# A change to a kernel

A Trainium2 kernel in raw Bass. Each change is traced through the code before it is run; then its result is given, and at the end why.

## The inputs

From the reference program:

~~~python
D_MODEL = 1024
BATCH = 1
SEQ = 2048
DEPTH = 1
DEC_BATCH = 8
DEC_SEQ = 1
PAST_LEN = 8192
PAGE_SIZE = 128
MIX_WIDTH = D_MODEL
ATT_WIDTH = MIX_WIDTH // 2
SSM_WIDTH = MIX_WIDTH - ATT_WIDTH
HEAD_DIM = 64
N_ATT_HEADS = ATT_WIDTH // HEAD_DIM
SSM_GROUP_CH = 16
N_SSM_GROUPS = SSM_WIDTH // SSM_GROUP_CH
SSM_STATE = 64
IN_WIDTH = 3 * ATT_WIDTH + SSM_WIDTH
D_FF = 2816
CONV_W = 3
Q_BLOCK = 128
RMS_EPS = 1e-6
DT_MIN = 1e-3
DT_MAX = 1e-1
SB_BIAS_INIT = -6.0
kernel_name = "hymba_stickbreak_s5_convffn_step"
~~~

The reference program's inputs, by name, type and shape:

~~~text
x_prompt: float32 [1, 2048, 1024]
x_sample: float32 [8, 1, 1024]
cache_k: float32 [1, 640, 128, 8, 64]
cache_v: float32 [1, 640, 128, 8, 64]
state_ssm_re: float32 [1, 8, 32, 64]
state_ssm_im: float32 [1, 8, 32, 64]
state_ffn_conv: float32 [1, 8, 2, 2816]
page_table: int32 [8, 64]
g_pre_mix: float32 [1, 1024]
w_in: float32 [1, 1024, 2048]
sb_bias: float32 [1, 8]
g_att_out: float32 [1, 512]
lam_re: float32 [1, 32, 64]
lam_im: float32 [1, 32, 64]
log_dt: float32 [1, 32]
b_re: float32 [1, 32, 64, 16]
b_im: float32 [1, 32, 64, 16]
c_re: float32 [1, 32, 16, 64]
c_im: float32 [1, 32, 16, 64]
d_skip: float32 [1, 32, 16]
w_glu: float32 [1, 512, 512]
g_ssm_out: float32 [1, 512]
w_out: float32 [1, 1024, 1024]
g_post_mix: float32 [1, 1024]
g_pre_ffn: float32 [1, 1024]
w_gate: float32 [1, 1024, 2816]
w_up: float32 [1, 1024, 2816]
conv_w: float32 [1, 3, 2816]
conv_b: float32 [1, 2816]
w_down: float32 [1, 2816, 1024]
g_post_ffn: float32 [1, 1024]
~~~

## The kernel

This version passes the check below. Parts that the changes do not touch are left out, as marked.

~~~python
import math
from contextlib import ExitStack
import concourse.bass as bass
from concourse import mybir
F32 = mybir.dt.float32
F32R = mybir.dt.float32r
I32 = mybir.dt.int32
ALU = mybir.AluOpType
ACT = mybir.ActivationFunctionType
AX = mybir.AxisListType
P = 128
D = 1024
KD = D // P
# ... lines 14 to 24 left out
FT = FF // P
# ... lines 26 to 38 left out
KH = KD // 2
OPS = 7
K1, K6, K2, K7, K5, K4, K3 = range(OPS)
# ... lines 42 to 56 left out
    def sem(self, name):
        self.signals.append(self.nc.alloc_semaphore(name=f"{self.name}_{name}"))
        return self.signals[-1]
# ... lines 60 to 83 left out
def project_qku(nc, A, keep, xh, xl):
    with ExitStack() as ctx:
# ... lines 86 to 105 left out
        normed, turned, gained, x_hi, x_lo = (m.sem(n) for n in ("normed", "turned", "gained", "x_hi", "x_lo"))
# ... lines 107 to 136 left out
        with nc.Block() as block:
# ... lines 138 to 194 left out
            def _(act):
# ... lines 196 to 201 left out
                def high(t):
                    _, n, cols = place(t)
                    act.wait_ge(gained, t + 1)
                    act.activation(tokens(xh, t * P, n), xg[:, t % 2, :, 0:n], ACT.Copy).then_inc(x_hi, 1)
# ... lines 206 to 284 left out
            def _(dve):
# ... lines 286 to 298 left out
                def low(t):
                    _, n, cols = place(t)
                    dve.wait_ge(x_hi, t + 1)
                    dve.tensor_tensor(tokens(xl, t * P, n), xg[:, t % 2, :, 0:n], tokens(xh, t * P, n).bitcast(F32), ALU.subtract
                                      ).then_inc(x_lo, 1)
                def split(x, i):
                    dve.wait_ge(w_hi[x], i + 1)
                    dve.tensor_tensor(wl[x][:], w[x][:], wh[x][:].bitcast(F32), ALU.subtract).then_inc(w_lo[x], 1)
# ... lines 307 to 471 left out
def project_v(nc, A, keep, xh, xl, pre):
    with ExitStack() as ctx:
# ... lines 474 to 492 left out
        with nc.Block() as block:
# ... lines 494 to 547 left out
            def _(dve):
                for k in range(KD):
                    dve.wait_ge(w_hi, k + 1)
                    dve.tensor_tensor(wvl[:, k, :], wv[:, k % WS, :], wvh[:, k, :].bitcast(F32), ALU.subtract).then_inc(w_lo, 1)
# ... lines 552 to 560 left out
                def cmul(out_re, out_im, a_re, a_im, b_re, b_im, t0, t1, t2, t3):
# ... lines 562 to 565 left out
                    free(tt(out_re, t0, t1, ALU.subtract))
# ... lines 567 to 623 left out
                chain(tt(s(13), s(10), s(11), ALU.subtract))
# ... lines 625 to 630 left out
                def over_steps(out, x, y, px, py, n, op, negate):
# ... lines 632 to 638 left out
                    if negate:
                        chain(stt(out, tmp[:, 0, 0:size], -1.0, tmp[:, 1, 0:size], ALU.mult, ALU.subtract))
# ... lines 641 to 643 left out
                for z in range(2):
# ... lines 645 to 647 left out
                    over_steps(flat(0), cT[:, 0, pa], cT[:, 1, pa], powers[0], powers[1], n, ALU.subtract, False)
# ... lines 649 to 672 left out
                chain(tt(low_x[:, 0:size], flat[0], flat[1], ALU.subtract))
# ... lines 674 to 703 left out
def stage_ssm(nc, A, keep, pre):
    with ExitStack() as ctx:
# ... lines 706 to 741 left out
        with nc.Block() as block:
# ... lines 743 to 798 left out
            def _(dve):
# ... lines 800 to 808 left out
                def cmul(out_re, out_im, a_re, a_im, b_re, b_im, t0, t1, t2, t3):
# ... lines 810 to 813 left out
                    free(tt(out_re, t0, t1, ALU.subtract))
# ... lines 815 to 842 left out
                for a in range(PAIRS):
                    dve.wait_ge(rotated, 2 * a + 2)
                    tt(r_(a, 0), r_(a, 0), r_(a, 3), ALU.add).then_inc(scan_steps, 1)
                    tt(r_(a, 1), r_(a, 1), r_(a, 2), ALU.subtract).then_inc(scan_steps, 1)
# ... lines 847 to 861 left out
                    tt(Hs[:, 0, a, 1:NC + 1], r_(a, 4), r_(a, 3), ALU.subtract).then_inc(h_ready, 1)
# ... lines 863 to 877 left out
            def _(pe):
# ... lines 879 to 951 left out
                for n in range(8):
                    if n >= 2 and n % 2 == 0:
                        pe.wait_ge(fin_copied, 2 + n // 2)
                    elif n >= 2:
# ... lines 956 to 970 left out
def stage_attention(nc, A, keep):
# ... lines 972 to 982 left out
    with ExitStack() as ctx:
        m = Stage(nc, ctx, "att")
        ident = keep["ident"]
        NX, NW, NZ = 4, 4, 5
# ... lines 987 to 991 left out
        X = m.sb("X", [P, NX, CH])
# ... lines 993 to 1071 left out
        with nc.Block() as block:
            @block.sync
            def _(sp):
# ... lines 1075 to 1091 left out
                def load_pages(which, place, sem, row, n, free):
# ... lines 1093 to 1097 left out
                    if free is not None:
# ... lines 1099 to 1119 left out
                def round_(b, first, last):
# ... lines 1121 to 1125 left out
                    for n in range(NKK):
# ... lines 1127 to 1129 left out
                        elif not last:
# ... lines 1131 to 1158 left out
            def _(pool):
# ... lines 1160 to 1177 left out
                def sums_round(b):
                    for u in range(NU):
                        o, x = cols(u), X[:, u % NX, :]
# ... lines 1181 to 1194 left out
            def _(act):
# ... lines 1196 to 1223 left out
                def round_(b, steps, first, last, rest):
                    for s in steps:
# ... lines 1226 to 1228 left out
                        if not rest:
                            x = X[:, s % NX, cols(s):]
                            act.wait_ge(z_ready, b * NU + s + 1)
                            if not first or s >= NX:
                                act.wait_ge(logw_ready, units_to(b, s, NX, first))
                                act.wait_ge(s_part, b * SUMS[-1] + (SUMS[s - NX] if s >= NX else SUMS[NU + s - NX] - SUMS[-1]))
# ... lines 1235 to 1238 left out
                        if u is not None:
# ... lines 1240 to 1244 left out
                        if u is not None and U[u][1] == 0:
# ... lines 1246 to 1251 left out
                        if u is not None and U[u][1] == 0:
# ... lines 1253 to 1270 left out
            def _(dve):
# ... lines 1272 to 1276 left out
                for n in range(BP - 1):
                    dve.wait_ge(bias_rounded, n + 1)
                    tt(bias_left[:], (bias_left if n else bias_all)[:], bias_part[:, n, :].bitcast(F32), ALU.subtract).then_inc(bias_cut, 1)
# ... lines 1280 to 1302 left out
                def split(b, c):
# ... lines 1304 to 1306 left out
                    tt(qlb[0:HD, cs], qf[0:HD, i, :], qhh[0:HD, cs].bitcast(F32), ALU.subtract).then_inc(qk_lo, 1)
                    tt(khl[low, cs], kf[low, i, :], khl[low, cs].bitcast(F32), ALU.subtract).then_inc(qk_lo, 1)
# ... lines 1309 to 1316 left out
                def round_(b, steps, first, last, rest):
                    for s in steps:
# ... lines 1319 to 1321 left out
                        def softplus():
                            r, u = behind(b, s, 1, first, rest)
                            if u is None:
                                return
                            x, z = X[:, u % NX, cols(u):], bank[:, u % NZ, cols(u):]
# ... lines 1327 to 1333 left out
                        if u is not None and U[u][1] == 0:
# ... lines 1335 to 1389 left out
            def _(pe):
# ... lines 1391 to 1422 left out
                def round_(b, steps, first, last_head, rest):
                    for s in steps:
# ... lines 1425 to 1442 left out
                        if u is not None:
# ... lines 1444 to 1446 left out
                            last = pe.matmul(bank[:, u % NZ, o:], negtri[:], X[:, u % NX, o:], start=False, stop=True,
# ... lines 1448 to 1455 left out
                        if u is not None and u % 2 == 1:
# ... lines 1457 to 1488 left out
def ffn_ahead(nc, ctx, bank):
    m = Stage(nc, ctx, "ahead")
    with ExitStack() as rounded:
        mr = Stage(nc, rounded, "rounded")
        wf_r = mr.far("wf", [P, 2, 4, KH, P], F32R)
        S_r = mr.far("S", [P, 2, KH, P], F32R)
        wop = mr.far("wop", [P, OPS, 2, KH, P], F32R)
    wf = m.far("wf", [P, 2, 4, KH, P])
    S = m.far("S", [P, 2, KH, P])
    wop_raw = m.far("wop_raw", [P, OPS, 2, KH, P])
# ... lines 1499 to 1506 left out
def x_piece(A, b, n):
    k, q = n // KH, n % KH
    sums = {K5: 0, K4: 1, K7: 2, K6: 3}
    if k in sums:
        row = ((b * 4 + sums[k]) * KH + q) * P
        return A["xsum"][row:row + P, :]
    row, o = (q if k == K1 else KH + q) * P, (2 * b + (k == K3)) * CH
    return A["xnT"][row:row + P, o:o + CH]
def weight_part(early, k, s):
    wf, S = early["wf"], early["S"]
    return {K1: wf[:, s, A11], K6: S[:, 1], K2: wf[:, s, A12], K7: wf[:, s, A21], K5: S[:, 0], K4: wf[:, s, A22], K3: wf[:, s, A12]}[k]
def weight_sums(pool, early, s, n, which):
    wf, S, w_sum, tt = early["wf"], early["S"], early["w_sum"], pool.tensor_tensor
    for j in which:
# ... lines 1521 to 1524 left out
        elif j == 1:
            tt(S[:, 1], S[:, 0], wf[:, s, A11], ALU.subtract).then_inc(w_sum, 1)
        elif j == 2:
            tt(wf[:, s, A21], wf[:, s, A11], wf[:, s, A21], ALU.subtract).then_inc(w_sum, 1)
        else:
            tt(wf[:, s, A12], wf[:, s, A12], S[:, 1], ALU.subtract).then_inc(w_sum, 1)
def stage_mix(nc, A, keep, ahead):
    bank = Stage(nc, ahead, "tail").ps("bank", [P, 8, CH])
    with ExitStack() as outer:
# ... lines 1534 to 1537 left out
        with ExitStack() as ctx:
# ... lines 1539 to 1553 left out
            with nc.Block() as block:
# ... lines 1555 to 1629 left out
                def _(dve):
                    def z_low(tc):
                        o, n = chunk(tc)
                        dve.wait_ge(z_hi, tc)
                        dve.tensor_tensor(zl[:, tc % 2, :, 0:n], zT[:, :, o:o + n], zh[:, tc % 2, :, 0:n].bitcast(F32), ALU.subtract
                                          ).then_inc(z_lo, 1)
                    for k in range(QT):
                        dve.wait_ge(wg_hi, k + 1)
                        dve.tensor_tensor(wgl[:, k, :], wg[:, k, :], wgh[:, k, :].bitcast(F32), ALU.subtract).then_inc(wg_lo, 1)
                        dve.wait_ge(z0_hi, k + 1)
                        dve.tensor_tensor(zl[:, 0, k, :], zT[:, k, 0:CH], zh[:, 0, k, :].bitcast(F32), ALU.subtract).then_inc(z0_lo, 1)
                    i = 0
                    for tc in range(NCH + 1):
# ... lines 1643 to 1645 left out
                        for co in range(QT):
# ... lines 1647 to 1659 left out
                            if tc < NCH and co % 2 == 1:
                                k = i // 2
                                dve.wait_ge(wo_hi, k + 1)
                                dve.tensor_tensor(wol[:, k, :], wo[:, k % 2, :], woh[:, k, :].bitcast(F32), ALU.subtract).then_inc(wo_lo, 1)
                            i += 1
                    dve.wait_ge(wo_lo, KD)
        early = ffn_ahead(nc, ahead, bank)
        with ExitStack() as ctx:
# ... lines 1668 to 1685 left out
            older, newer = m.sb("older", [P, KD, P]), m.sb("newer", [P, 2, KH, P])
# ... lines 1687 to 1707 left out
            newer_of = lambda t: rowbuf[:, 1, :].rearrange("p (r k n) -> p r k n", r=2, k=KH) if t == LASTP else newer
# ... lines 1709 to 1721 left out
            with nc.Block() as block:
                @block.sync
                def _(sp):
# ... lines 1725 to 1760 left out
                    def load_older(t):
# ... lines 1762 to 1765 left out
                        elif i:
# ... lines 1767 to 1845 left out
                def _(act):
# ... lines 1847 to 1855 left out
                    def ffn_split_w(k):
                        if k in (K1, K2, K4):
                            act.wait_ge(w_loaded[1 if k == K4 else 0][0], 16)
                        else:
                            act.wait_ge(early["w_sum"], {K5: 1, K6: 2, K7: 3, K3: 4}[k])
# ... lines 1861 to 1864 left out
                    def tile(t, s):
# ... lines 1866 to 1871 left out
                        if now(t, W_AT + 1):
                            for k in (K7, K5, K4, K3):
# ... lines 1874 to 1892 left out
                def _(dve):
                    stt, tt = dve.scalar_tensor_tensor, dve.tensor_tensor
                    def prepare(t, s):
# ... lines 1896 to 1900 left out
                        tt(mixl[:, s, :, 0:n], mix[:, s, :, 0:n], mixh[:, s, :, 0:n].bitcast(F32), ALU.subtract).then_inc(mix_lo, 1)
# ... lines 1902 to 1912 left out
                    def sum_tokens(t, s):
# ... lines 1914 to 1916 left out
                        lower, upper = xt[:, s, 0:KH], xt[:, s, KH:]
# ... lines 1918 to 1920 left out
                        tt(older[:, 0:KH], lower, older[:, 0:KH], ALU.subtract).then_inc(x_summed, 1)
                        tt(newer[:, 0], upper, lower, ALU.subtract).then_inc(x_summed, 1)
                        dve.wait_ge(x_summed, 4 * i + 1)
                        tt(newer[:, 1], upper, older[:, 0:KH], ALU.subtract).then_inc(x_summed, 1)
                        dve.wait_ge(x_summed, 4 * i + 3)
                        tt(older[:, KH:], older[:, KH:], newer[:, 1], ALU.subtract).then_inc(x_summed, 1)
                    def ffn_split_w(k):
                        dve.wait_ge(w_hi, k + 1)
                        tt(wop[:, k, 1], weight_part(early, k, 0), wop[:, k, 0].bitcast(F32), ALU.subtract).then_inc(w_lo, 1)
# ... lines 1930 to 1933 left out
                    def tile(t, s):
# ... lines 1935 to 1940 left out
                        if now(t, W_AT + 1):
                            for k in (K7, K5, K4, K3):
# ... lines 1943 to 2020 left out
def stage_ffn(nc, A, keep, early):
    with ExitStack() as ctx:
# ... lines 2023 to 2027 left out
        LASTG = 2 * FT
# ... lines 2029 to 2036 left out
        with ExitStack() as rounded:
            mr = Stage(nc, rounded, "rounded")
            stage_r = mr.sb("stage", [P, 2, CH], F32R)
            xw = mr.sb("xw", [P, 4, 2, KH, CH], F32R)
        stage = m.sb("stage", [P, 2, CH])
        xw_raw = m.sb("xw_raw", [P, 4, 2, KH, CH])
        with ExitStack() as gates:
            ma = Stage(nc, gates, "gate")
            xr = ma.sb("xr", [P, OPS - 4, 2, KH, CH], F32R)
# ... lines 2046 to 2052 left out
        conv = work[:, 0:8 * CH].rearrange("p (s n) -> p s n", s=4)
        hsum = work[:, 8 * CH:12 * CH].rearrange("p (s n) -> p s n", s=4)
        up = work[:, 12 * CH:14 * CH]
        m1 = work[:, 14 * CH:15 * CH]
        gbuf = work[:, 15 * CH:17 * CH + CW - 1]
        x_first, first_loaded = early["x_first"], early["first_loaded"]
        conv_half = [conv[:, n // 2, (n % 2) * CH:(n % 2 + 1) * CH] for n in range(8)]
        x_slots = [stage[:, 0, :], stage[:, 1, :]] + conv_half[4:] + conv_half[:4] + [hsum[:, 0, :], hsum[:, 1, :]]
        NXS0, NXS = len(x_slots), 6
        raw = wf[:].rearrange("p s q k c -> p (s q k c)")
        NA = 3
        a_raw = [raw[:, 0:AW1], raw[:, AW1:2 * AW1], a_far[:]]
        ring = wop[:].rearrange("p o h k c -> p (o h k c)")
        a_op = [[ring[:, (2 * n + h) * AW1:(2 * n + h + 1) * AW1].rearrange("p (f t) -> p f t", t=P) for h in range(2)] for n in range(2)]
        halves = lambda x: x.rearrange("p (h n) -> p h n", h=2)
        def ring_slots(first, second, third, most, end):
            flat = most[:].rearrange("p o h k n -> p (o h k n)")
            return ([first[:], halves(second[:].rearrange("p s k c -> p (s k c)")),
                     halves(third[:].rearrange("p s q k c -> p (s q k c)")[:, 2 * AW1:2 * AW1 + 2 * CH])]
                    + [halves(flat[:, x * 2 * CH:(x + 1) * 2 * CH]) for x in range(16)]
                    + [halves(end[:].rearrange("p o h k c -> p (o h k c)")[:, 4 * AW1:4 * AW1 + 2 * CH])])
        wd_op = ring_slots(stage_r, early["S_r"], early["wf_r"], xw, wop)
        wd_in = ring_slots(stage, S, wf, xw_raw, early["wop_raw"])
        NW = len(wd_op)
        XW0 = 3
        def wd_raw(n, h):
            return wd_in[n % NW][:, 1 - h]
        def xop(k, h):
            return xw[:, k, h] if k < 4 else xr[:, k - 4, h]
        A_B, B_B, C_B, S_B = 0, 1, 2, 6
        S_G, S_U = 2 * P, 2 * P + NS
        SD_B, TL_B, JUNK_B = 4, 7, 5
        NTG = (FT + GRP - 1) // GRP
        last_gates = C[0:CW - 1 + NS, 1, 0].rearrange("p u n -> p (u n)")[:, 0:FF]
        y_s, x1_s, c_s = C[0:NS, 0, :, 0, :], C[0:NS, 0, :, 1, :], C[0:NS, 0, :, 3, :]
        sd_up, sd_sum = C[0:2 * QUAD, 0, 0, 2, :], C[0:2 * QUAD, 0, 1, 2, :]
        xs_loaded, x_hi, x_ready = m.sems("xs_loaded", NXS0), m.sem("x_hi"), m.sems("x_ready", OPS)
        prod = m.sem("prod")
        m1_ready, c11_ready, u2_ready, u3_ready, c22_ready, c21_ready, c12_ready = (
            m.sem(n) for n in ("m1_ready", "c11_ready", "u2_ready", "u3_ready", "c22_ready", "c21_ready", "c12_ready"))
        carried, tapped, saved, gelu_ready, h_ready = (m.sem(n) for n in ("carried", "tapped", "saved", "gelu_ready", "h_ready"))
        hraw_stored, hsum_stored, hsummed = m.sems("hraw_stored", 2), m.sems("hsum_stored", 4), m.sem("hsummed")
        tails_zeroed, hs_zeroed, xs_zeroed, xsmp_loaded = (m.sem(n) for n in ("tails_zeroed", "hs_zeroed", "xs_zeroed", "xsmp_loaded"))
        s_made, s_copied, s_ready = m.sem("s_made"), m.sem("s_copied"), m.sem("s_ready")
        s_saved, s_tapped, s_gelu, s_h = m.sem("s_saved"), m.sem("s_tapped"), m.sem("s_gelu"), m.sem("s_h")
        wd_loaded, wd_sum, wd_hi, wd_lo, wd_used = m.sems("wd_loaded", NW), m.sem("wd_sum"), m.sem("wd_hi"), m.sem("wd_lo"), m.sem("wd_used")
        a_loaded, a_hi, a_lo, acc = m.sems("a_loaded", NA), m.sem("a_hi"), m.sem("a_lo"), m.sem("acc")
        c_act, c_dve = m.sem("c_act"), m.sem("c_dve")
        g_loaded, squared, mean_ready, r_ready, scaled, y_ready = (
            m.sem(n) for n in ("g_loaded", "squared", "mean_ready", "r_ready", "scaled", "y_ready"))
        x1_loaded, y_stored = m.sems("x1_loaded", 2), m.sems("y_stored", 2)
        tails_turned, tails_copied, conv_stored = m.sem("tails_turned"), m.sem("tails_copied"), m.sem("conv_stored")
        sd_used, sd_upper, sd_summed, sd_placed = m.sem("sd_used"), m.sem("sd_upper"), m.sem("sd_summed"), m.sem("sd_placed")
        s_squared, s_mean, s_r, s_scaled, s_y, s_x1, s_stored = (
            m.sem(n) for n in ("s_squared", "s_mean", "s_r", "s_scaled", "s_y", "s_x1", "s_stored"))
        mixed_out, waited = m.sem("mixed_out"), m.sem("waited")
        def tiles(eng, body):
            for g in range(4):
                body(g, g, g, g // 2)
            with eng.Fori(1, 5) as i:
                for j in range(4):
                    body(i * 4 + j, i * 4 + j, j, i * 2 + j // 2)
            for g in range(FT - 2, LASTG):
                body(g, g % FT, g % 4, g // 2)
        def known(g, low, high=LASTG):
            return isinstance(g, int) and low <= g < high
        def at(eng, sem, n):
            if not isinstance(n, int) or n > 0:
                eng.wait_ge(sem, n)
        NX = OPS * KH
        AHEAD = 2
        def x_slot(b, n):
            return n % NXS if b else (n - NFIRST) % NXS0
        def x_loads(b, n):
            s = x_slot(b, n)
            first = sum(x_slot(0, x) == s for x in range(NFIRST, n + 1 if b == 0 else NX))
            return 16 * (first + (sum(x_slot(1, x) == s for x in range(n + 1)) if b else 0))
        def x_raw(b, n):
            return x_first[:, FIRST_SLOT[n]] if b == 0 and n < NFIRST else x_slots[x_slot(b, n)]
# ... lines 2132 to 2140 left out
        def ops_of(s, plan):
            i, u = divmod(s, STEPS)
            if plan is SPLITS and u == 0:
                i -= 1
            if i < 0 or i + 1 >= OPS:
# ... lines 2146 to 2153 left out
        LASTS = OPS * STEPS
# ... lines 2155 to 2166 left out
        with nc.Block() as block:
            @block.sync
            def _(sp):
                w_v = [A[x][0].rearrange("(k p) c -> p k c", p=P) for x in ("w_gate", "w_up")]
                def weights(g, f, s):
                    at(sp, w_lo, g * OPS - OPS)
                    if known(g, FT + 2):
                        sp.wait_ge(s_made, g - FT - 1)
                    sp.nop().then_inc(waited, 1)
                    for j in range(2):
                        sp.dma_start(wf[:, s, 2 * j:2 * j + 2].rearrange("p q k c -> p (q k) c"), w_v[j][:, :, bass.ds(f * P, P)]
                                     ).then_inc(w_loaded[j][s], 16)
                def store_h(g, f, j, h2):
                    b = 1 if known(g, FT + 1, LASTG + 1) else 0
                    cols = bass.ds((h2 - 1) * P if f is None else f // 2 * P, P)
                    def out(i, src, sem):
                        o = (i * 2 + b) * CH
                        sp.dma_start(A["hop"][o:o + CH, cols].rearrange("(q c) t -> c q t", c=P),
                                     src.rearrange("c (q t) -> c q t", t=P)).then_inc(sem, 16)
                    sp.wait_ge(h_ready, g)
                    sp.nop().then_inc(waited, 1)
                    out(1, conv[:, (j - 2) % 4, 0:CH], hraw_stored[0])
                    out(3, conv[:, (j - 1) % 4, CH:], hraw_stored[1])
                    for n, (i, x) in enumerate(((0, 0), (5, 1), (2, 2), (4, 3), (6, 0))):
                        sp.wait_ge(hsummed, h2 * 5 - 4 + n)
                        sp.nop().then_inc(waited, 1)
                        out(i, hsum[:, x, :], hsum_stored[x])
                def load_x(b, n):
                    ahead = n - (NXS if b else NXS0)
                    if b == 0 and n == NFIRST + 2:
                        for s in range(2):
                            sp.wait_ge(early["x1_stored"][s], 16 * (T // P // 2 + 1 - s))
                            sp.wait_ge(early["xt_stored"][s], 16 * (T // P // 2 + 1 - s))
                        sp.wait_ge(early["sums_stored"], 16 * T // P)
                        sp.nop().then_inc(mixed_out, 1)
                    if b == 0 and ahead >= NFIRST:
                        sp.wait_ge(x_ready[ahead // KH], 1 + ahead % KH)
                    if b and n == 0:
                        sp.wait_ge(x_ready[K3], KH)
                    if b and n == 2:
                        for x in range(2):
                            sp.wait_ge(hraw_stored[x], 16 * (PAIRS_F - 1))
                        sp.wait_ge(hsummed, 5 * (PAIRS_F - 1))
                    if b and ahead >= 0:
                        sp.wait_ge(x_ready[ahead // KH], KH + 1 + ahead % KH)
                    s = x_slot(b, n)
                    sp.dma_start(x_slots[s], x_piece(A, b, n)).then_inc(xs_loaded[s], 16)
                def load_wd(n):
                    i, p = divmod(n, PAIRS_F)
                    if n >= NW:
                        i0, p0 = divmod(n - NW, PAIRS_F)
                        if p0 < PAIRS_F - 1:
                            sp.wait_ge(wd_used, i0 * (PAIRS_F - 1) + p0 + 1)
                        else:
                            sp.wait_ge(acc, (i0 + 1) * STEPS)
                    elif n >= XW0:
                        sp.wait_ge(prod, (LASTG - 1) * OPS + min((n - XW0) // 4 + 1 if n < NW - 1 else OPS, OPS))
                    elif n:
                        sp.wait_ge(w_lo, LASTG * OPS)
                        sp.wait_ge(s_made, FT)
                    else:
                        sp.wait_ge(x_ready[K3], 2 * KH)
                    for h, (odd, d) in enumerate(PAIRED[i]):
                        r = (2 * p + odd) * P
                        sp.dma_start(wd_raw(n, h), A["w_down"][0, r:r + P, d * CH:(d + 1) * CH]).then_inc(wd_loaded[n % NW], 16)
                def load_a(s):
                    i, u = divmod(s, STEPS)
                    if s < 2:
                        sp.wait_ge(w_lo, LASTG * OPS)
                        sp.wait_ge(s_made, FT)
                    elif s == 2:
                        for done in (c11_ready, c21_ready, c12_ready, saved):
                            sp.wait_ge(done, LASTG)
                        sp.wait_ge(tapped, LASTG * CW)
                    else:
                        sp.wait_ge(a_lo, s - NA + 1)
                    if s == 0:
                        for x in range(2):
                            sp.wait_ge(hraw_stored[x], 16 * PAIRS_F)
                        for x in range(4):
                            sp.wait_ge(hsum_stored[x], 16 * PAIRS_F * (2 if x == 0 else 1))
                    if s == 4:
                        for x in range(2):
                            sp.wait_ge(hraw_stored[x], 16 * 2 * PAIRS_F)
                        for x in range(4):
                            sp.wait_ge(hsum_stored[x], 16 * 2 * PAIRS_F * (2 if x == 0 else 1))
                    o = ((i * 2 + u // 4) * 4 + u % 4) * P
                    sp.dma_start(a_raw[s % NA], A["hop"][o:o + P, :]).then_inc(a_loaded[s % NA], 16)
                def body(g):
                    if g == FT - 2:
                        load_x(1, 0)
                        load_x(1, 1)
                    if g < LASTG - 2:
                        weights(g + 2, (g + 2) % FT, g % 2)
                    if g == LASTG - 2:
                        load_wd(0)
                    if g == LASTG - 1:
# ... lines 2264 to 2274 left out
                    if g == FT - 1:
                        for n in range(NXS, NX):
                            load_x(1, n)
                for n in range(NFIRST, NX):
# ... lines 2279 to 2301 left out
                for s in range(LASTS):
# ... lines 2303 to 2314 left out
                    if r is not None:
# ... lines 2316 to 2322 left out
                    elif s and row_of(s - 1) is not None:
                        store_y(row_of(s - 1))
                    if s == 6 * STEPS + 1:
                        sp.wait_ge(y_stored[0], 16 * STEPS)
                        sp.dma_start(x1_s, A["x1"][T:NT, :].rearrange("p (c n) -> p c n", c=2)).then_inc(s_x1, 16)
                    if s == LASTS - 2:
                        sp.wait_ge(s_y, 1)
                        sp.dma_start(A["y_sample"].rearrange("b o (c n) -> (b o) c n", c=2), x1_s).then_inc(s_stored, 16)
                store_y(2 * STEPS - 1)
                sp.wait_ge(s_stored, 16)
                sp.wait_ge(conv_stored, 48)
                for x in range(2):
                    sp.wait_ge(y_stored[x], 16 * STEPS)
            @block.gpsimd
            def _(pool):
                tt = pool.tensor_tensor
                pool.memset(xs[:], 0.0).then_inc(xs_zeroed, 1)
                pool.memset(tails[:, :, 0:CW - 1], 0.0).then_inc(tails_zeroed, 1)
                pool.memset(hs[:], 0.0).then_inc(hs_zeroed, 1)
                pool.wait_ge(xs_zeroed, 1)
                pool.wait_ge(early["xt_stored"][0], 16 * (T // P // 2 + 1))
                with nc.allow_non_contiguous_dma(reason="eight tokens per channel"):
                    pool.dma_start(xs[:, :, 0:NS], A["xnT"].rearrange("(k p) n -> p k n", p=P)[:, :, T:NT]).then_inc(xsmp_loaded, 16)
                def prepare(g, s, h2):
                    for j in range(2):
                        pool.wait_ge(w_loaded[j][s], h2 * 16 + 16)
                    if known(g, FT):
                        pool.wait_ge(s_made, g - FT + 1)
                    pool.wait_ge(w_lo, g * OPS - OPS + K5 + 1)
                    weight_sums(pool, early, s, g, (0, 1, 2))
                def finish(g, s):
                    pool.wait_ge(w_lo, g * OPS + K2 + 1)
                    weight_sums(pool, early, s, g, (3,))
                def body(g, j, h2):
                    if not known(g, LASTG - 1):
# ... lines 2358 to 2363 stand in the diff
                    for j in range(4):
                        body(i * 4 + j, j, i * 2 + j // 2)
                for g in range(FT - 2, LASTG):
                    body(g, g % 4, g // 2)
                def norm(r):
                    v = st[:, r % 2]
                    pool.wait_ge(squared, r + 1)
                    at(pool, scaled, r - 1)
                    tt(v[:, 1:2], v[:, 0:1], eps[:], ALU.add).then_inc(mean_ready, 1)
                    pool.wait_ge(mean_ready, r + 1)
                    tt(v[:, 1:2], v[:, 1:2], mhalf[:], ALU.pow).then_inc(r_ready, 1)
                def norm_samples():
                    v = st[0:NS, 2]
                    pool.wait_ge(s_squared, 1)
                    tt(v[:, 1:2], v[:, 0:1], eps[0:NS, :], ALU.add).then_inc(s_mean, 1)
                    pool.wait_ge(s_mean, 1)
                    tt(v[:, 1:2], v[:, 1:2], mhalf[0:NS, :], ALU.pow).then_inc(s_r, 1)
                for s in range(LASTS):
                    if s and row_of(s - 1) is not None:
                        norm(row_of(s - 1))
                    if s == 6 * STEPS + 5:
                        norm_samples()
                norm(2 * STEPS - 1)
            @block.tensor
            def _(pe):
                def product(g, k, s, first):
                    pe.wait_ge(w_lo, g * OPS + k + 1)
                    b = 3 * s + (A_B, B_B, A_B, B_B, C_B, B_B, C_B)[k]
                    if k in (K1, K6, K5):
                        at(pe, {K1: c11_ready, K6: c21_ready, K5: c12_ready}[k], g - 1)
                    else:
                        pe.wait_ge({K2: m1_ready, K7: u2_ready, K4: u3_ready, K3: c22_ready}[k], g + 1)
                    for q in range(KH):
                        if first is not None:
                            pe.wait_ge(x_ready[k], first * KH + 1 + q)
                        for n, (w, x) in enumerate(((0, 0), (0, 1), (1, 0))):
                            mm = pe.matmul(bank[:, b, :], wop[:, k, w, q], xop(k, x)[:, q], start=(k in (K1, K6, K5) and q == 0 and n == 0),
                                           stop=(q == KH - 1 and n == 2), skip_group_check=True)
                    mm.then_inc(prod, 1)
                def sample_channels(x):
                    for j in range(2):
                        pe.wait_ge(w_loaded[j][x % 2], 16 * (FT // 2 + x // 2 + 1))
                    if x == 0:
                        pe.wait_ge(xsmp_loaded, 16)
                    at(pe, s_h, x)
                    w = wf[:, x % 2].rearrange("p (j h) k c -> p j (h k) c", j=2)
                    for k in range(KD):
                        q = k % GRP
                        mm = pe.matmul(bank[q * QUAD:(q + 1) * QUAD, S_B, 0:2 * P], xs[:, k, :], w[:, :, k, :],
                                       start=(k < GRP), stop=(k >= KD - GRP), skip_group_check=True)
                    mm.then_inc(s_made, 1)
                def turn_samples(x):
                    pe.wait_ge(s_copied, x + 1)
                    for q in range(2):
                        mm = pe.matmul(bank[:, S_B, S_G + q * NS:S_G + (q + 1) * NS], s_rows[:, q, :], sel[:], start=True, stop=True,
                                       skip_group_check=True)
                    mm.then_inc(s_ready, 1)
                def turn_tails(c):
                    end = min(GRP * (c + 1), FT)
                    if c == 0:
                        pe.wait_ge(saved, LASTG)
                        pe.wait_ge(s_saved, FT)
                    else:
                        pe.wait_ge(tails_copied, c)
                    for f in range(GRP * c, end):
                        mm = pe.transpose(bank[0:CW - 1 + NS, TL_B, (f % GRP) * P:(f % GRP + 1) * P], tails[:, f, :], ident[:])
                    mm.then_inc(tails_turned, 1)
                def body(g, f, j, h2):
                    sampled = known(g, FT - 1, LASTG - 1)
                    if sampled:
                        sample_channels(g - FT + 1)
                    first = 0 if known(g, 0, 1) else 1 if known(g, FT, FT + 1) else None
                    for k in range(OPS):
# ... lines 2437 to 2477 left out
            def _(act):
                def split(g, k, s, h2):
                    if k in (K1, K2, K4):
                        act.wait_ge(w_loaded[1 if k == K4 else 0][s], h2 * 16 + 16)
                    else:
                        act.wait_ge(w_sum, g * 4 + {K5: 1, K6: 2, K7: 3, K3: 4}[k])
                    act.wait_ge(prod, g * OPS - OPS + k + 1)
                    act.activation(wop[:, k, 0], weight_part(early, k, s), ACT.Copy).then_inc(w_hi, 1)
                def split_x(b, k, q):
                    n = k * KH + q
                    if b == 0 and n < NFIRST:
                        act.wait_ge(first_loaded, 16 * NFIRST)
                    elif b == 0 and n == NFIRST + 2:
# ... lines 2491 to 2494 left out
                    if b:
                        act.wait_ge(prod, (FT - 1) * OPS + k + 1)
                    act.activation(xop(k, 0)[:, q], x_raw(b, n), ACT.Copy).then_inc(x_hi, 1)
# ... lines 2498 to 2506 left out
                def split_a(s):
                    act.wait_ge(a_loaded[s % NA], 16 * (s // NA + 1))
                    if s < 2:
                        act.wait_ge(prod, (LASTG - 1) * OPS + 3 * (s + 1))
# ... lines 2511 to 2513 left out
                for k in range(AHEAD):
                    for q in range(KH):
                        split_x(0, k, q)
                def body(g, f, j, h2):
                    s = j % 2
                    turn = known(g, FT - 1, FT)
                    sampled = known(g, FT - 1, LASTG - 1)
                    last = known(g, LASTG - 1)
                    for k in range(OPS):
                        if k == K1:
                            act.wait_ge(prod, g * OPS + k + 1)
                            at(act, c21_ready, g)
                            act.activation(m1, bank[:, 3 * s + A_B, :], ACT.Copy).then_inc(m1_ready, 1)
                        if k == K2:
                            act.wait_ge(prod, g * OPS + k + 1)
                            at(act, tapped, g * CW)
                            act.activation(gbuf[:, CW - 1:CW - 1 + CH], bank[:, 3 * s + A_B, :], ACT.Copy).then_inc(c11_ready, 1)
                        if known(g, 0, 1) and k + AHEAD < OPS:
                            for q in range(KH):
# ... lines 2533 to 2547 left out
                        if k == K6 and not known(g, 0, 1):
# ... lines 2549 to 2552 left out
                        if turn:
                            for q in range(KH):
# ... lines 2555 to 2580 left out
                for s in range(LASTS):
# ... lines 2582 to 2593 left out
                    if s and row_of(s - 1) is not None:
# ... lines 2595 to 2613 left out
            def _(dve):
                ts, tt, stt = dve.tensor_scalar, dve.tensor_tensor, dve.scalar_tensor_tensor
                def split(g, k, s):
                    dve.wait_ge(w_hi, g * OPS + k + 1)
                    tt(wop[:, k, 1], weight_part(early, k, s), wop[:, k, 0].bitcast(F32), ALU.subtract).then_inc(w_lo, 1)
                def split_x(b, k, q):
                    n = k * KH + q
                    dve.wait_ge(x_hi, b * NX + n + 1)
                    tt(xop(k, 1)[:, q], x_raw(b, n), xop(k, 0)[:, q].bitcast(F32), ALU.subtract).then_inc(x_ready[k], 1)
                def sum_wd(n):
# ... lines 2624 to 2629 left out
                    tt(wd_raw(n, 0), wd_raw(n, 0), wd_raw(n, 1), ALU.subtract if i in MINUS else ALU.add).then_inc(wd_sum, 1)
                def split_wd(n):
                    dve.wait_ge(wd_hi, n + 1)
                    tt(wd_op[n % NW][:, 1], wd_raw(n, 0), wd_op[n % NW][:, 0].bitcast(F32), ALU.subtract).then_inc(wd_lo, 1)
                def split_a(s):
                    dve.wait_ge(a_hi, s + 1)
                    tt(a_op[s % 2][1], a_raw[s % NA].rearrange("p (f t) -> p f t", t=P), a_op[s % 2][0].bitcast(F32), ALU.subtract
                       ).then_inc(a_lo, 1)
                def multiply(g, j):
                    dve.wait_ge(gelu_ready, g + 1)
                    dve.wait_ge(c21_ready, g + 1)
                    tt(conv[:, j, :], conv[:, j, :], up, ALU.mult).then_inc(h_ready, 1)
                def sum_h(g, j, h2, which):
                    if which:
                        dve.wait_ge(h_ready, g)
                    e, o = conv[:, (j - 2) % 4], conv[:, (j - 1) % 4]
                    for n in which:
                        x, a, b, op = ((0, e[:, 0:CH], o[:, 0:CH], ALU.add), (1, e[:, CH:], o[:, CH:], ALU.add),
                                       (2, e[:, 0:CH], o[:, CH:], ALU.add), (3, o[:, 0:CH], o[:, CH:], ALU.subtract),
                                       (0, e[:, CH:], e[:, 0:CH], ALU.subtract))[n]
                        at(dve, hsum_stored[x], h2 * 32 - (16 if n == 4 else 32) if x == 0 else h2 * 16 - 16)
                        tt(hsum[:, x, :], a, b, op).then_inc(hsummed, 1)
                for k in range(AHEAD):
                    for q in range(KH):
                        split_x(0, k, q)
                dve.wait_ge(tails_zeroed, 1)
                dve.wait_ge(hs_zeroed, 1)
                def taps(g, f, j, h2):
                    one = lambda x: x[:, bass.ds(f, 1)].rearrange("p o n -> p (o n)")
                    p, tl, c = one(prm), one(tails), conv[:, j, :]
                    tap = lambda k: p[:, TAP + k:TAP + k + 1]
                    at(dve, saved, g)
                    ts(gbuf[:, 0:CW - 1], tl[:, 0:CW - 1], 1.0, None, ALU.mult).then_inc(carried, 1)
                    dve.wait_ge(carried, g + 1)
                    dve.wait_ge(c11_ready, g + 1)
                    dve.wait_ge(c12_ready, g + 1)
                    if not known(g, 0, 4):
                        dve.wait_ge(hraw_stored[j % 2], h2 * 16 - 16)
                        dve.wait_ge(hsummed, h2 * 5 - 5)
                    if known(g, 0, 4):
                        dve.wait_ge(x_ready[K3], KH)
                    if known(g, FT, FT + 2):
                        dve.wait_ge(x_ready[K3], 2 * KH)
                    ts(c, gbuf[:, 0:PASS], tap(0), p[:, BIAS:], ALU.mult, ALU.add).then_inc(tapped, 1)
                    for k in (1, 2):
                        dve.wait_ge(tapped, g * CW + k)
                        stt(c, gbuf[:, k:k + PASS], tap(k), c, ALU.mult, ALU.add).then_inc(tapped, 1)
                    ts(tl[:, 0:CW - 1], gbuf[:, PASS:], 1.0, None, ALU.mult).then_inc(saved, 1)
                def sample_taps(x):
                    px, gs = prm[:, x, :], bank[:, S_B, S_G:S_G + NS]
                    taps_of = lambda k: px[:, TAP + k:TAP + k + 1]
                    dve.wait_ge(s_ready, x + 1)
                    at(dve, s_h, x)
                    dve.tensor_copy(tails[:, x, CW - 1:], gs).then_inc(s_saved, 1)
                    ts(small[:], px[:, 0:TAP:2], taps_of(0), px[:, BIAS:], ALU.mult, ALU.add).then_inc(s_tapped, 1)
                    for k, v in ((1, px[:, 1:TAP:2]), (2, gs)):
                        dve.wait_ge(s_tapped, x * CW + k)
                        stt(small[:], v, taps_of(k), small[:], ALU.mult, ALU.add).then_inc(s_tapped, 1)
                def body(g, f, j, h2):
                    b = lambda x: bank[:, 3 * (j % 2) + x, :]
                    turn = known(g, FT - 1, FT)
                    sampled = known(g, FT - 1, LASTG - 1)
                    last = known(g, LASTG - 1)
                    t1 = gbuf[:, CW - 1 + CH:]
                    for k in range(OPS):
                        if k in (K6, K7, K5, K4, K3):
                            dve.wait_ge(prod, g * OPS + k + 1)
                        if k == K6:
                            dve.wait_ge(m1_ready, g + 1)
                            at(dve, tapped, g * CW)
                            at(dve, saved, g)
                            tt(t1, m1, b(B_B), ALU.add).then_inc(u2_ready, 1)
                        if k == K7:
                            at(dve, h_ready, g)
                            tt(up[:, CH:], m1, b(B_B), ALU.add).then_inc(u3_ready, 1)
                        if k == K5:
                            dve.wait_ge(u3_ready, g + 1)
                            tt(up[:, CH:], up[:, CH:], b(C_B), ALU.add).then_inc(c22_ready, 1)
                        if k == K4:
                            dve.wait_ge(c22_ready, g + 1)
                            tt(up[:, 0:CH], m1, b(B_B), ALU.add).then_inc(c21_ready, 1)
                        if k == K3:
                            dve.wait_ge(u2_ready, g + 1)
                            tt(t1, t1, b(C_B), ALU.add).then_inc(c12_ready, 1)
                            if last:
                                split_wd(9)
                                split_wd(10)
                                split_a(1)
                            taps(g, f, j, h2)
                        if known(g, 0, 1) and k + AHEAD < OPS:
                            for q in range(KH):
                                split_x(0, k + AHEAD, q)
                        if not last:
                            split(g + 1, k, (j + 1) % 2)
                        else:
                            for n in ((0,), (1, 2), (3,), (4,), (5, 6), (7, 8), ())[k]:
                                split_wd(n)
                            if k == K5:
                                split_a(0)
                        if k == K6 and not known(g, 0, 1):
                            multiply(g - 1, (j - 1) % 4)
                        if j % 2 == 0 and not known(g, 0, 1):
                            sum_h(g, j, h2, {K2: (0, 1), K7: (2,), K5: (3,), K4: (4,)}.get(k, ()))
                        if k == K7 and sampled:
                            sample_taps(g - FT + 1)
                        if k == K4 and sampled:
                            x = g - FT + 1
# ... lines 2737 to 2743 stand in the diff
                sum_h(LASTG, LASTG % 4, LASTG // 2, range(5))
                def gather(s):
                    i, u = divmod(s, STEPS)
                    if not DVE_READS[i]:
                        return
                    p, c = bank[:, s % 3, :], lambda th, d: C[:, th, d, u, :]
                    dve.wait_ge(acc, s + 1)
                    add = lambda x, op: tt(x, x, p, op).then_inc(c_dve, 1)
                    if i == 1:
                        dve.wait_ge(c_act, act_reads(u))
                        add(c(0, 1), ALU.add)
                    elif i == 2:
                        dve.wait_ge(c_act, act_reads(STEPS + u))
                        add(c(0, 0), ALU.add)
                        add(c(1, 1), ALU.add)
                    elif i == 3:
                        dve.wait_ge(c_dve, dve_reads(s - STEPS))
                        add(c(0, 0), ALU.add)
                    elif i == 4:
                        dve.wait_ge(c_dve, dve_reads(s - STEPS))
                        add(c(0, 0), ALU.add)
                    elif i == 5:
                        dve.wait_ge(c_act, act_reads(3 * STEPS + u))
                        dve.wait_ge(c_dve, dve_reads(2 * STEPS + u))
                        add(c(1, 0), ALU.add)
                        add(c(1, 1), ALU.subtract)
                    else:
                        dve.wait_ge(c_dve, dve_reads(s - STEPS))
                        add(c(1, 1), ALU.add)
                def finish(s):
                    r = row_of(s)
                    th, u = divmod(r, STEPS)
# ... lines 2776 to 2783 left out
                for s in range(LASTS):
# ... lines 2785 to 2794 left out
                    if s and row_of(s - 1) is not None:
# ... lines 2796 to 2809 left out
def hybrid_layer(nc, A):
    for name, shape in (("qT", [AW, NT]), ("kT", [AW, NT]), ("uT", [AW, NS]), ("uS", [P, G * NC]), ("zT", [AW, NT]), ("attT", [AW, NT]),
                        ("ssT", [AW, NT]), ("x1", [NT, D]), ("xnT", [D, NT]),
                        ("hop", [OPS * T // 2, FT // 2 * P]), ("xsum", [2 * 4 * KH * P, CH])):
        A[name] = nc.dram_tensor(name + "_dram", shape, F32).ap()
    with ExitStack() as ctx:
# ... lines 2816 to 2821 left out
        with ExitStack() as ahead:
            stage_ffn(nc, A, keep, stage_mix(nc, A, keep, ahead))
# ... lines 2824 to 2847 left out
~~~

## The check

Each version is built for the chip and then run in the instruction-level simulator with its race detector on. The run must end, and the outputs must be finite and agree with the reference within bounds. A version can fail by a data race, a semaphore race, a deadlock, NaN or inf, wrong values, a read of memory that it has not written, or a refusal by the build. The simulator fills memory that was never written with NaN and refuses most reads of bytes that still belong to an earlier tile.

## Change 1, to the kernel above

~~~diff
--- before.py
+++ after.py
@@ -2358,6 +2358,12 @@
                         if not known(g, 0, 1):
                             prepare(g + 1, (j + 1) % 2, h2 + j % 2)
                         finish(g + 1, (j + 1) % 2)
+                    if known(g, FT - 1, FT):
+                        for k in range(OPS):
+                            n = k * KH + KH - 1
+                            pool.wait_ge(x_hi, NX + n + 1)
+                            pool.tensor_tensor(xop(k, 1)[:, KH - 1], x_raw(1, n), xop(k, 0)[:, KH - 1].bitcast(F32), ALU.subtract
+                                               ).then_inc(x_ready[k], 1)
                 for g in range(4):
                     body(g, g, g // 2)
                 with pool.Fori(1, 5) as i:
@@ -2737,7 +2743,7 @@
                             dve.wait_ge(s_gelu, x + 1)
                             tt(hs[:, x, 0:NS], small[:], bank[:, S_B, S_U:S_U + NS], ALU.mult).then_inc(s_h, 1)
                         if turn:
-                            for q in range(KH):
+                            for q in range(KH - 1):
                                 split_x(1, k, q)
                 tiles(dve, body)
                 multiply(LASTG - 1, (LASTG - 1) % 4)
~~~

### Trace

1. The diff.
   - Hunk 1, Pool `body`: after `finish` at g = FT-1, seven subtractions (k = 0..6, q = KH-1) read `x_raw(1, n)` and `xop(k, 0)[:, KH-1]`, write `xop(k, 1)[:, KH-1]`, wait on `x_hi` and increment `x_ready[k]`.
   - Hunk 2, Vector `body`: the `turn` loop covers `range(KH - 1)`.

   Constants: KH = 4, OPS = 7, NX = 28, NXS = 6, FT = 2816/128 = 22, so the tile is g = 21.

2. Coverage and legality. Vector writes q = 0, 1, 2 and Pool writes q = 3, with n = 3, 7, ..., 27. `x_hi` NX+n+1 is 32 for k = 0 and 56 for k = 6, the same formula as Vector's `split_x`. Each piece is written once, and each `x_ready[k]` still ends at 4 + 3 + 1 = 8. The operands `x_slots`, `xw` and `xr` are in SBUF. The Trainium skill bars GPSIMD from PSUM, and no operand is there. The new operands are legal, and the high half is written before the `x_hi` it waits for.

3. Does Pool's position deadlock? `finish(22)` waits for `w_lo` at 22*7+2+1 = 157, which is Vector's `split(22, K2)` in body 21. Before it, Vector needs pieces n = 0..2 and 4..6. Load 6 needs `x_ready[0]` >= 5; load 7 needs 6 and load 8 needs 7, all reachable from Vector alone. Load 9 (ahead = 3) needs 8, so Pool must have done n = 3. The weight split for K2 on Scalar must come before its x splits for k = 2; those lines are partly left out. Vector's printed order puts `split(g + 1, k, ...)` before the `turn` loop. No printed line shows a cycle.

4. Later consumers of the total: `taps` waits for `x_ready[K3]` at 2 * KH = 8, and `load_wd(0)` for the same. Pool reaches k = 6 without needing anything from body 22. Totals agree.

5. `x_ready[k]` was incremented by Vector alone, so value 4+j meant pieces 0..j-1 in order. Now two engines increment it. Do intermediate waits still identify pieces? They exist in `load_x`: `sp.wait_ge(x_ready[ahead // KH], KH + 1 + ahead % KH)`, and in `product`: `pe.wait_ge(x_ready[k], first * KH + 1 + q)`.

6. k = 0 and 1. Pool's first subtraction follows `w_lo` 157, which Vector increments after its `split_x(1, 0, 0..2)` and `split_x(1, 1, 0..2)`. The Trainium skill makes Vector's queue strict FIFO, with increments fired on completion. Pool's increment therefore comes after Vector's three there: 5, 6, 7, then 8. These two close.

7. k = 2 (K2), n = 8..11. Vector issues `split(22, 2)`, which gives 157, and only then `split_x(1, 2, 0..2)`. Pool's k = 2 instruction waits only for `x_hi` >= 28+11+1 = 40, Scalar's split of n = 11. Scalar reaches n = 11 once load 11 (ahead = 5, `x_ready[1]` >= 6) has landed; it does not wait for Vector's pieces 8, 9, 10. With `x_hi` = 40, Vector's waits of 37, 38 and 39 are met too, but nothing makes Vector execute first. If Vector lags, Pool's increment takes `x_ready[2]` from 4 to 5 with n = 8 still unread.

8. What can go through? Load 14 has ahead = 8 and waits for `x_ready[2]` >= 5; its slot is 14 % 6 = 2, the slot of n = 8. SP first passes load 12 (`x_ready[1]` >= 7) and load 13 (>= 8), both independent of Vector's k = 2 pieces. Pool's increment can meet the 5, and the DMA may overwrite slot 2 while Vector still has to read `x_raw(1, 8)`. Loads 15 and 16, at 6 and 7, are ambiguous the same way: 7 may be Vector q = 0, 1 plus Pool q = 3, with n = 10 unread in slot 4.

9. Could TensorE be misled too? `product(22, K2)` waits for `m1_ready` 23, which Scalar raises in body 22 after reading n = 27; load 27 followed load 17, which needed `x_ready[2]` >= 8. That consumer is ordered by its other waits. The SP waits of step 8 have no such cover. Load 17 over n = 11 waits for 8, so Pool's own source is safe.

10. Ranking. The build and the counts stand. The fault is structural: SP's waits for 5, 6 and 7 on `x_ready[2]` can be met by unordered increments of two engines. The overwritten-slot data race follows from that ambiguity and needs an unlucky schedule, while the ambiguous wait exists on every schedule. The forecast is a semaphore race, with the data race on `x_slots` as its consequence.

Verdict before the run: it fails with a semaphore race (chance of passing: 5 in 100).

### Result

The version failed with a semaphore race.

~~~text
SemaphoreRace: Pool (I-16068) increments semaphore 128:ffn_x_ready2 from 7 to 8 and is not ordered after SP (I-15090)'s wait for it >= 5, which can be met by DVE (I-24804) (incremented it to 5) and also by this update: on hardware the wait may pass after either.
~~~

## Trying a fix

Steps 7 and 8 found it: the message's Pool update (7 to 8) on `ffn_x_ready2` is K2's q = 3 piece, SP's wait for 5 is load 14's, DVE's is n = 8. Pool's increment must follow Vector's third, at 7, for every k.

~~~diff
--- before.py
+++ after.py
@@ -2363,4 +2363,5 @@
                             n = k * KH + KH - 1
                             pool.wait_ge(x_hi, NX + n + 1)
+                            pool.wait_ge(x_ready[k], 2 * KH - 1)
                             pool.tensor_tensor(xop(k, 1)[:, KH - 1], x_raw(1, n), xop(k, 0)[:, KH - 1].bitcast(F32), ALU.subtract
                                                ).then_inc(x_ready[k], 1)
~~~

Pool's increment now follows the three Vector increments that waits for 5, 6 and 7 count, so only it can make 8. Totals stay 8. The risk is a deadlock: Vector's pieces of k need Pool's last piece only from smaller k, through the loads, and the weight sums for tile 22 precede the loop. The old low half is guarded through `x_hi`, which follows `prod`. A hidden fault in left-out lines remains possible. Chance of passing: 90 in 100.

The patched version passed the check.

The run confirms that one added wait, `x_ready[k]` at 2 * KH - 1 = 7, clears the race with no deadlock and that values agree; the patched version was not run on a chip. It cures the fault and keeps Pool's seven subtractions. From k = 2 on it gives up Pool's overlap with Vector's pieces 0 to 2 of the same k, whose data Pool does not need; for k = 0 and 1 that order already held through `w_lo` (step 6). No other printed place needs mending.

## Why change 1 failed

For a wait for at least a count, an increment that the wait did not count is safe if it is ordered after the wait, or after the increments that the wait counted. The message applies this rule: Pool's update was ordered after neither. Before the change Vector alone raised `x_ready[k]`, in queue order, so each count named one piece.

A chip could be harmed: an early pass lets the DMA refill the slot before Vector reads `x_raw(1, 8)`. The Trainium skill's overview says engines run in parallel, ordered only by semaphores. That schedule was not run and needs Vector to lag.

The trace in hindsight. Steps 7 and 8 decided it, and both hold. The target in step 3, `w_lo` at 22*7+2+1 = 157 for `finish(22)`, recounts correctly. Steps 3 and 7 lean on Scalar lines left out, and step 3 says so. The message settles the doubt of step 5 about intermediate waits for SP. The overwrite of slot 2 was not reported. In the patched version the wait for 5 can be met by Vector's increment alone, so that overwrite is closed too.

To carry over. When part of a loop moves to another engine but keeps incrementing the old semaphore, check each intermediate wait for which pieces it stands for, not only the final total.
